# A change to a kernel

A Trainium2 kernel in raw Bass. Each change is traced through the code before it is run; then its result is given, and at the end why.

## The inputs

From the reference program:

~~~python
D_MODEL = 1024
BATCH = 1
SEQ = 512
DEPTH = 2
GRID_W = 64
CTX_LEN = 256
EPS = 1e-6
LN_EPS = 64e-5
MIX_W = D_MODEL
CHUNK = 128
A_GROUPS = 4
A_WIDTH = MIX_W // 2
A_GDIM = A_WIDTH // A_GROUPS
B_HEAD = 64
B_WIDTH = MIX_W // 2
B_HEADS = B_WIDTH // B_HEAD
DECAY_LORA = 64
AAA_LORA = 64
GATE_LORA = 128
C_WIDTH = MIX_W
C_HEADS = 4
C_HEAD = C_WIDTH // C_HEADS
QKV_BLOCK = 4
C_CHUNK = 128
D_FF = 2816
N_EVEN = (DEPTH + 1) // 2
N_ODD = DEPTH // 2
AB_IN = 2 * A_WIDTH + 3 * B_WIDTH + 2 * DECAY_LORA + 2 * AAA_LORA + GATE_LORA
C_IN = 2 * C_WIDTH + 4 * C_HEADS
_first_inputs = first_inputs
_narrow_inputs = first_inputs
DN_HEADS = 4
DN_DK = 128
DN_DV = 128
DN_QK = DN_HEADS * DN_DK
DN_V = DN_HEADS * DN_DV
DN_CONV = 5
CHUNK_2 = 64
N_DIR = 2
CF_WIDTH = 512
CF_CONV = 31
N_BRANCH = 2
D_IN = sum(SIZES)
_drawn_inputs = setup_inputs
def setup_inputs(seed=0):
    out = dict(first_inputs(seed))
    for name, value in second_inputs(seed + 1).items():
        if name != "x":
            out[name + "_2"] = value
    return out
def setup_inputs(seed=0):
    import zlib
    import numpy as np
    out = dict(_drawn_inputs(seed))
    spreads = {}
    factors = {'dn_norm_w_2': 3.445,
     'cf_conv_b_2': 8.0,
     'cf_ln_w_2': 5.789,
     'cf_ln_b_2': 8.0,
     'gate_b_2': 8.0}
    for name, (base, spread) in spreads.items():
        noise = np.random.default_rng([zlib.crc32(name.encode()), seed]).standard_normal(out[name].shape)
        drawn = base * np.exp(spread * noise) if base else spread * noise
        out[name] = __import__('jax').numpy.asarray(drawn.astype(out[name].dtype))
    for name, factor in factors.items():
        out[name] = (out[name] * factor).astype(out[name].dtype)
    return out
~~~

## The kernel

This version passes the check below. Parts that the changes do not touch are left out, as marked.

~~~python
from contextlib import ExitStack, contextmanager
import math
import concourse.bass as bass
from concourse import mybir
F32 = mybir.dt.float32
F32R = mybir.dt.float32r
ALU = mybir.AluOpType
ACT = mybir.ActivationFunctionType
AX = mybir.AxisListType.X
P = 128
D = 1024
KD = D // P
CTX, LAT = 256, 512
# ... lines 14 to 18 left out
RC = 64
RDECAY = math.exp(-0.5)
MC = 128
# ... lines 22 to 34 left out
def rwkv_constants():
# ... lines 36 to 43 left out
    for d in range(2):
        strict = (s < t) if d == 0 else (s > t)
        for lv in range(6):
            w = 1 << lv
# ... lines 48 to 51 left out
def delta_constants():
# ... lines 53 to 62 left out
    for d in range(2):
        strict = (s < t) if d == 0 else (s > t)
        for lv in range(7):
            w = 1 << lv
# ... lines 67 to 83 left out
        if who.turn is None or self not in who.per:
# ... lines 85 to 114 left out
def build(nc, A, out, ctx):
    SIGNALS.clear()
    V, S, G, M = nc.vector, nc.scalar, nc.gpsimd, nc.tensor
# ... lines 118 to 124 left out
    def parts_at(name, n, before=0):
# ... lines 126 to 159 left out
    arena = sb("arena", ARENA)
    psum = [ctx.enter_context(nc.psum_tensor(f"bank{i}", [P, 512], F32)) for i in range(8)]
    class Room:
        def __init__(self, at=0, end=ARENA, where=arena):
# ... lines 164 to 168 left out
    def cols(name, at=0, n=1):
# ... lines 170 to 186 left out
    dve_step = signal("dve_step")
# ... lines 188 to 203 left out
    def link(e, step, ins):
        ins.then_inc(step.sem, 1)
        e.wait_ge(step)
# ... lines 207 to 224 left out
    def split_pool(pool, n, high, start):
# ... lines 226 to 228 left out
        def one(j):
# ... lines 230 to 234 left out
            G.tensor_tensor(ring_low[slot][:, :], w, wh.bitcast(F32), ALU.subtract).then_inc(split_ready.sem, 1)
# ... lines 236 to 262 left out
    def part(t, at=0):
# ... lines 264 to 328 left out
        at = (i * KD + k) * 2 + (seg[0] == 0)
        return modv[:, at:at + 1]
    def split_dve(dve, segs, high, ready):
        lo, hi = segs[0][0], segs[-1][0] + segs[-1][1]
        for k in range(KD):
# ... lines 334 to 336 left out
            V.tensor_tensor(hlT[:, k, lo:hi], h, hh.bitcast(F32), ALU.subtract)
# ... lines 338 to 400 left out
    def ada_dve(dve):
        dve.wait_ge(prod)
        link(dve, dve_step, V.tensor_tensor(mods[:, :].rearrange("p (n s) -> p n s", s=2),
                                            psum[7][:, 0:192].rearrange("p (n s) -> p n s", s=2),
                                            cols("ada_b", 0, 96).unsqueeze(2).to_broadcast([P, 96, 2]), ALU.add))
    def modv_dve(dve, layer):
        mod = mods[:, 96 * layer:96 * layer + 96].rearrange("p (i k s) -> p i k s", i=6, s=2)
        mv = modv[:, :].rearrange("p (i k s) -> p i k s", i=6, s=2)
        for a, pre, post in ((0, "mix_pre", "mix_post"), (3, "ffn_pre", "ffn_post")):
            wpre = cols(pre, 8 * layer, 8).unsqueeze(2).to_broadcast([P, 8, 2])
            wpost = cols(post, 8 * layer, 8).unsqueeze(2).to_broadcast([P, 8, 2])
# ... lines 412 to 437 left out
    level_mask = [[rcons[:, RC * (4 + 6 * d + lv):RC * (5 + 6 * d + lv)] for lv in range(6)] for d in range(2)]
# ... lines 439 to 441 left out
        at = (0 if seg[0] == 0 else CTX + 1) + tap
# ... lines 443 to 539 left out
    def spatial_dve(dve):
# ... lines 541 to 547 left out
        V.tensor_tensor(groups(vtok), groups(vtok), vstat[:, 0:24].unsqueeze(2).to_broadcast([P, 24, P]),
                        ALU.mult).then_inc(made.sem, 1)
        for g in range(4):
            dve.wait_ge(prod)
            for seg in BOTH:
                n = seg[1] // P
                z = vsq_flat[:, seg[0]:seg[0] + seg[1]]
                ins = V.scalar_tensor_tensor(z.rearrange("p (n t) -> p n t", n=n),
                                             bank_of(g % 2, seg).rearrange("p (n t) -> p n t", n=n), cols("a_gv", g),
                                             bs_rep[:, P * g:P * g + P].unsqueeze(1).to_broadcast([P, n, P]),
# ... lines 558 to 583 left out
    def lora_act(act):
        for kind, d, j in LORA:
            act.wait_ge(prod_act)
            for seg in BOTH:
# ... lines 588 to 590 left out
                elif kind == 0:
# ... lines 592 to 630 left out
    def four(bank, at=0):
# ... lines 632 to 637 left out
    def rwkv_pe(pe):
        B = [[psum[4 * d + i] for i in range(4)] for d in range(2)]
        for i in range(NCH):
# ... lines 641 to 657 left out
            for lv in range(1, 6):
                for d in range(2):
                    pe.wait_ge(made)
                    p = four(B[d][0])
                    each_head(lambda j: p[:, j, :], lambda j: LM[d][lv % 2][:, j, :],
                              lambda j: XX[d][:, 0, j, :]).then_inc(prod_act.sem, 1)
                for d in range(2):
                    pe.wait_ge(made_act)
                    dx, dt = four(B[d][1]), four(B[d][1], 256)
                    if lv < 5:
# ... lines 668 to 697 left out
    def rwkv_act(act):
        B = [[psum[4 * d + i] for i in range(4)] for d in range(2)]
        for i in range(NCH):
# ... lines 701 to 711 left out
            for lv in range(1, 6):
# ... lines 713 to 721 left out
    def rwkv_dve(dve):
        B = [[psum[4 * d + i] for i in range(4)] for d in range(2)]
        eye = ident64.unsqueeze(1).to_broadcast([P, 4, RC])
# ... lines 725 to 727 left out
        for i in range(NCH):
# ... lines 729 to 737 left out
            for d in range(2):
                dve.wait_ge(prod)
                level = lambda lv: level_mask[d][lv].unsqueeze(1).to_broadcast([P, 4, RC])
                mask = order_mask[d].unsqueeze(1).to_broadcast([P, 4, 2, RC])
                banks = [B[d][a][:, :].rearrange("p (j a t) -> p j a t", j=4, a=2) for a in range(2)]
                link(dve, dve_step, V.tensor_tensor(SC[d][0], banks[0], mask, ALU.mult))
                link(dve, dve_step, V.tensor_tensor(LM[d][0], SC[d][0][:, :, 0, :], level(0), ALU.mult))
                V.tensor_tensor(SC[d][1], banks[1], mask, ALU.mult)
                V.scalar_tensor_tensor(XX[d][:, 1], LM[d][0], -1.0, eye, ALU.mult, ALU.add).then_inc(made.sem, 1)
            for d in range(2):
                level = lambda lv: level_mask[d][lv].unsqueeze(1).to_broadcast([P, 4, RC])
                V.tensor_tensor(LM[d][1], SC[d][0][:, :, 0, :], level(1), ALU.mult)
                dve.wait_ge(prod)
                V.scalar_tensor_tensor(XX[d][:, 0], four(B[d][0]), -1.0, eye, ALU.mult, ALU.add).then_inc(made.sem, 1)
            for lv in range(1, 6):
                for d in range(2):
                    level = lambda lv: level_mask[d][lv].unsqueeze(1).to_broadcast([P, 4, RC])
                    if lv < 5:
                        V.tensor_tensor(LM[d][(lv + 1) % 2], SC[d][0][:, :, 0, :], level(lv + 1), ALU.mult)
                    dve.wait_ge(prod)
                    p = B[d][1][:, :].rearrange("p (a j t) -> p a j t", a=2, j=4)
                    if lv < 5:
                        V.tensor_tensor(XX[d], XX[d], p, ALU.subtract).then_inc(made.sem, 1)
                    else:
                        V.tensor_tensor(XX[d][:, 1], XX[d][:, 1], p[:, 1], ALU.subtract).then_inc(made.sem, 1)
            for d in range(2):
# ... lines 764 to 766 left out
                V.tensor_tensor(ST[d], ST[d], PCOL[d].unsqueeze(2).to_broadcast([P, 4, RC]), ALU.mult)
# ... lines 768 to 800 left out
    def rwkv_out_dve(dve):
# ... lines 802 to 810 left out
        spread = lambda a: ystat[:, a:a + 48].unsqueeze(2).to_broadcast([P, 48, RC])
        link(dve, dve_step, V.tensor_tensor(y, y, spread(0), ALU.subtract))
# ... lines 813 to 857 left out
    froom.at = HH_FFN
# ... lines 859 to 893 left out
    def ffn_dve(dve, layer, segs):
# ... lines 895 to 900 left out
        with dve.repeat(KF // 2, {tile_read: 4, dve_step: 18, gelu_ready: 2}) as t:
            for q in range(2):
                w = lambda dy, dx: vec[:, bass.ds(t * 2 + (COL["ffn_conv"] + KF * (9 * layer + 3 * dy + dx) + q), 1)]
                dve.wait_ge(tile_read, 2)
                for n, (dy, dx) in enumerate(taps):
                    for seg in segs:
# ... lines 907 to 909 left out
                        elif dy == 1:
# ... lines 911 to 926 left out
    NL = LAT // MC
# ... lines 928 to 931 left out
    hacc = mroom.take(NL * D).rearrange("p (c f) -> p c f", c=NL)
# ... lines 933 to 947 left out
    rows = Room(0, NL * D, flat(hacc))
# ... lines 949 to 1000 left out
    def mlstm_mid_pe(pe):
# ... lines 1002 to 1025 left out
        for u in range(8):
            row = 32 * (u // 4) + u % 4
            ins = M.matmul(psum[7][:, 6 * u:6 * u + 6], ident[0:64, row:row + 1].to_broadcast([64, P]),
# ... lines 1029 to 1059 left out
    def mlstm_mid_dve(dve):
# ... lines 1061 to 1068 left out
        def weights(n):
            for a in range(3):
                ins = V.tensor_tensor(bdm[n % 2][:, P * a:P * a + P].rearrange("p (g o) -> p g o", o=4),
                                      bdw[:, a, n, :].unsqueeze(1).to_broadcast([P, 32, 4]),
# ... lines 1073 to 1079 left out
        link(dve, dve_step, V.scalar_tensor_tensor(RB[r, :], RX[r, :], 0.0, RW[r, :], ALU.min, ALU.subtract))
# ... lines 1081 to 1088 left out
        link(dve, dve_step, V.tensor_tensor(RA[r, :], RA[r, :], RB[r, :], ALU.subtract))
# ... lines 1090 to 1109 left out
        per = lambda at: mrow[r, at:at + 6].unsqueeze(2).to_broadcast([64, NC6, P])
        link(dve, dve_step, V.tensor_tensor(chunks(RW), chunks(RK), per(0), ALU.subtract))
        link(dve, dve_step, V.tensor_tensor(RX[r, :], RB[r, :], RK[r, :], ALU.add))
        link(dve, dve_step, V.tensor_tensor(mrow[r, 12:18], mrow[r, 6:12], mrow[r, 0:6], ALU.subtract))
        link(dve, dve_step, V.tensor_copy(RM[r, :], RK[r, :]))
        V.tensor_tensor(chunks(RK), chunks(RA), per(6), ALU.subtract).then_inc(to_act.sem, 1)
# ... lines 1116 to 1122 left out
    def mlstm_scan_pe(pe):
        def first(u):
# ... lines 1125 to 1129 left out
            M.matmul(b[:, P:2 * P], ident[0:64, row:row + 1].to_broadcast([64, P]), RM[0:64, P * c:P * c + P],
# ... lines 1131 to 1188 left out
    def mlstm_scan_dve(dve):
        seen = set()
        def first(u):
# ... lines 1192 to 1196 left out
            V.tensor_tensor(tb[u % 2], b[:, P:2 * P], neg128[d], ALU.subtract).then_inc(to_act.sem, 1)
# ... lines 1198 to 1232 left out
    def mlstm_out_pe(pe):
        pe.wait_ge(made)
        for n in range(KD):
            if n >= 2:
                pe.wait_ge(bonus_read)
            for c in range(NL):
# ... lines 1239 to 1247 left out
    def mlstm_out_dve(dve):
        h4 = hacc.rearrange("p c (h v) -> p (c h) v", h=4)
        sq = flat(vtk)[:, 0:NL * D].rearrange("p (m v) -> p m v", v=256)
# ... lines 1251 to 1255 left out
        V.tensor_tensor(h4, h4, mstat.unsqueeze(2).to_broadcast([P, 16, 256]), ALU.mult).then_inc(made.sem, 1)
# ... lines 1257 to 1265 left out
    qkvT = half(12)
    zaT = half(4)
    ktok, vtok2, oacc = (droom.take(NL * 512).rearrange("p (c h v) -> p c h v", c=NL, h=4) for _ in range(3))
# ... lines 1269 to 1271 left out
    lev_d = [[dmask[:, P * (4 + 7 * d + lv):P * (5 + 7 * d + lv)] for lv in range(7)] for d in range(2)]
    wab = droom.take(KD * 16).rearrange("p (k n) -> p k n", k=KD)
    alog = droom.take(16)
    cols4 = lambda: droom.take(32).rearrange("p (c m) -> p c m", c=NL)
    gl, beta, gx, Gc, Gt, eG, kdc, dl = (cols4() for _ in range(8))
# ... lines 1277 to 1285 left out
    AT, LT, PMd, RHd, STd, KDC, QD, DM, LMd0, LMd1, XD, XTd = ([f4() for _ in range(2)] for _ in range(12))
# ... lines 1287 to 1291 left out
    ccT = qkvT[:, 0:4, :]
    cfsq = qkvT[:, 4:8, :]
# ... lines 1294 to 1308 left out
    def delta_split_dve(dve, high, low):
        for k in range(KD):
            dve.wait_ge(to_dve)
            ins = V.tensor_tensor(low(k), hT[:, k, CTX:T], high[:, k, :].bitcast(F32), ALU.subtract)
        return ins
    def delta_in_pe(pe, l):
        block_starts["delta", l] = pe.items
        loaded(pe, 12 + 2 * l)
        for c in range(NL):
# ... lines 1318 to 1322 left out
    def delta_in_act(act, l):
        act.wait_ge(to_act)
        link(act, act_step, S.activation(gl, gx, ACT.Abs))
        link(act, act_step, S.activation(gl, gl, ACT.Exp, scale=-1.0))
        S.activation(gl, gl, ACT.Ln, bias=ones[:, 0:1]).then_inc(to_dve.sem, 1)
        link(act, act_step, S.activation(alog[:, 0:8], alog[:, 0:8], ACT.Exp))
        S.activation(beta, psum[6][:, 0:64].rearrange("p (c a m) -> p c a m", c=NL, a=2)[:, :, 1, :], ACT.Sigmoid)\
            .then_inc(to_dve.sem, 1)
        for i in range(13):
# ... lines 1332 to 1336 left out
            if i:
                act.wait_ge(to_act)
                S.activation(qkvT[:, i - 1, :], qkvT[:, i - 1, :], ACT.Silu)
        tiles_act(act, 4, lambda i, p: S.activation(zaT[:, i, :], bank_of(p, LATENT[0]), ACT.Silu), loop=False)
    def delta_in_dve(dve, l):
# ... lines 1342 to 1346 left out
        V.tensor_tensor(gx, psum[6][:, 0:64].rearrange("p (c a m) -> p c a m", c=NL, a=2)[:, :, 0, :],
                        alog[:, 8:16].unsqueeze(1).to_broadcast([P, NL, 8]), ALU.add).then_inc(to_act.sem, 1)
        dve.wait_ge(to_dve, 2)
        link(dve, dve_step, V.scalar_tensor_tensor(gl, gx, 0.0, gl, ALU.max, ALU.add))
        link(dve, dve_step, V.scalar_tensor_tensor(gl, gl, -1.0, alog[:, 0:8].unsqueeze(1).to_broadcast([P, NL, 8]),
                                                   ALU.mult, ALU.mult))
        for i in range(12):
            dve.wait_ge(tile_read)
            w = lambda tap: cols("qkv_conv", 12 * (5 * l + tap) + i)
            y = qkvT[:, i, :]
# ... lines 1357 to 1370 left out
    def delta_norm_act(act):
        for r in range(2):
            if r:
                act.wait_ge(to_act)
            S.activation(sqb, flat(qkvT)[:, 2048 * r:2048 * r + 2048], ACT.Square).then_inc(sq_ready.sem, 1)
            act.wait_ge(ms_ready)
            S.activation(msb, msb, ACT.Sqrt).then_inc(root_ready.sem, 1)
    def delta_norm_dve(dve):
        for r in range(2):
# ... lines 1380 to 1389 left out
            t = flat(qkvT)[:, 2048 * r:2048 * r + 2048]
            link(dve, dve_step, V.tensor_tensor(t, t, msb, ALU.mult))
    def delta_turn_pe(pe):
        for c in range(NL):
            for a in range(2):
                for h in range(4):
                    ins = M.matmul(psum[2 * c + a][:, P * h:P * h + P], qkvT[:, 4 + 4 * a + h, P * c:P * c + P], ident,
                                   start=True, stop=True)
            ins.then_inc(prod_act.sem, 1)
        pe.wait_ge(made_act)
        for c in range(NL):
            for d in range(2):
                at = 8 * c + 4 * d
                M.matmul(psum[0][:, at:at + 4], incl_d[d], gl[:, c, 4 * d:4 * d + 4], start=True, stop=True)
                ins = M.matmul(psum[0][:, 64 + at:64 + at + 4], ones, gl[:, c, 4 * d:4 * d + 4], start=True, stop=True)
        ins.then_inc(prod.sem, 1)
    def delta_turn_act(act):
        for c in range(NL):
            act.wait_ge(prod_act)
            b = 2 * c
            ins = S.activation(ktok[:, c], psum[b][:, :].rearrange("p (h v) -> p h v", h=4), ACT.Identity)
            if c == 0:
                ins.then_inc(made_act.sem, 1)
            S.activation(vtok2[:, c], psum[b + 1][:, :].rearrange("p (h v) -> p h v", h=4), ACT.Identity)
        act.wait_ge(to_act)
        link(act, act_step, S.activation(eG, Gc, ACT.Exp))
        link(act, act_step, S.activation(kdc, kdc, ACT.Exp))
        link(act, act_step, S.activation(dl, Gt, ACT.Exp))
    def delta_turn_dve(dve):
        dve.wait_ge(prod)
        link(dve, dve_step, V.tensor_copy(Gc, psum[0][:, 0:32].rearrange("p (c m) -> p c m", c=NL)))
        link(dve, dve_step, V.tensor_copy(Gt, psum[0][:, 64:96].rearrange("p (c m) -> p c m", c=NL)))
        V.tensor_tensor(kdc, Gt, Gc, ALU.subtract).then_inc(to_act.sem, 1)
        link(dve, dve_step, V.tensor_scalar(gx, Gc, -1.0, None, ALU.mult))
        for d in range(2):
            V.memset(STd[d], 0.0)
    def head_mm(dst, lhs, rhs, start=True, stop=True):
        for h in range(4):
            ins = M.matmul(dst[:, P * h:P * h + P], lhs(h), rhs(h), start=start, stop=stop)
        return ins
    def delta_scan_pe(pe):
        B = [[psum[4 * d + i] for i in range(4)] for d in range(2)]
        for i in range(NL):
            for d in range(2):
                c = i if d == 0 else NL - 1 - i
                at = slice(P * c, P * c + P)
                kc, qc = (lambda h: qkvT[:, 4 + h, at]), (lambda h: qkvT[:, h, at])
                if i:
                    pe.wait_ge(delta_through)
                head_mm(B[d][0], lambda h: gl[:, c, 4 * d + h:4 * d + h + 1].to_broadcast([P, P]), lambda h: incl_d[d])\
                    .then_inc(prod_act.sem, 1)
                head_mm(B[d][1], kc, kc)
                head_mm(B[d][2], kc, qc).then_inc(prod.sem, 1)
                head_mm(B[d][3], kc, lambda h: STd[d][:, h, :]).then_inc(prod.sem, 1)
            for lv in range(7):
                for d in range(2):
                    pe.wait_ge(made, 2 if d and lv > 1 else 1)
                    ins = head_mm(B[d][0], lambda h: LMd[d][lv % 2][:, h, :],
                                  (lambda h: ident) if lv == 0 else (lambda h: XD[d][:, h, :]))
                    ins.then_inc((prod if lv == 0 else prod_act).sem, 1)
                if lv == 0:
                    continue
                for d in range(2):
                    pe.wait_ge(made_act)
                    if d and lv > 1:
                        pe.wait_ge(made)
                    if lv < 6:
                        head_mm(B[d][1], lambda h: XTd[d][:, h, :], lambda h: PMd[d][:, h, :]).then_inc(prod.sem, 1)
                    head_mm(B[d][2], lambda h: PMd[d][:, h, :], lambda h: XTd[d][:, h, :]).then_inc(prod.sem, 1)
            for d in range(2):
                pe.wait_ge(made)
                head_mm(B[d][3], lambda h: XTd[d][:, h, :], lambda h: RHd[d][:, h, :]).then_inc(prod.sem, 1)
            for d in range(2):
                pe.wait_ge(made)
                for h in range(4):
                    hs = slice(P * h, P * h + P)
                    M.matmul(B[d][0][:, hs], QD[d][:, h, :], STd[d][:, h, :], start=True, stop=False)
                    ins = M.matmul(B[d][0][:, hs], AT[d][:, h, :], RHd[d][:, h, :], start=False, stop=True)
                head_mm(B[d][1], lambda h: KDC[d][:, h, :], lambda h: RHd[d][:, h, :]).then_inc(prod.sem, 1)
        delta_through.skip(pe, 2)
    def delta_scan_act(act):
# ... lines 1471 to 1481 stand in the diff
                ins.then_inc(to_dve.sem, 1)
            for lv in range(1, 7):
                for d in range(2):
                    act.wait_ge(prod_act)
                    S.activation(PMd[d], B[d][0][:, :].rearrange("p (h t) -> p h t", h=4), ACT.Identity)\
                        .then_inc(made_act.sem, 1)
    def delta_scan_dve(dve):
        B = [[psum[4 * d + i][:, :].rearrange("p (h t) -> p h t", h=4) for i in range(4)] for d in range(2)]
        eye = ident.unsqueeze(1).to_broadcast([P, 4, P])
        every = lambda t, c, d: t[:, c, 4 * d:4 * d + 4].unsqueeze(2).to_broadcast([P, 4, P])
        came = set()
        for i in range(NL):
            for d in range(2):
                c = i if d == 0 else NL - 1 - i
                at = slice(P * c, P * c + P)
                level = lambda lv: lev_d[d][lv].unsqueeze(1).to_broadcast([P, 4, P])
# ... lines 1498 to 1514 stand in the diff
                    if lv < 6:
                        V.tensor_tensor(LMd[d][(lv + 1) % 2], LT[d], level(lv + 1), ALU.mult)
                    dve.wait_ge(prod)
                    if lv == 0:
                        V.scalar_tensor_tensor(XD[d], B[d][0], -1.0, eye, ALU.mult, ALU.add).then_inc(made.sem, 1)
                        continue
                    if lv < 6:
# ... lines 1522 to 1527 stand in the diff
                V.tensor_tensor(RHd[d], B[d][3], every(beta, c, d), ALU.mult).then_inc(made.sem, 1)
            for d in range(2):
                c = i if d == 0 else NL - 1 - i
                dve.wait_ge(prod)
                link(dve, dve_step, V.tensor_tensor(STd[d], STd[d], every(dl, c, d), ALU.mult))
                V.tensor_tensor(STd[d], STd[d], B[d][1], ALU.add)
                if c in came:
                    ins = V.tensor_tensor(oacc[:, c], oacc[:, c], B[d][0], ALU.add)
                else:
                    came.add(c)
                    ins = V.tensor_copy(oacc[:, c], B[d][0])
                link(dve, delta_through, ins)
    def branch_pe(pe, l):
        block_starts["branch", l] = pe.items
        pe.wait_ge(made)
        split_product_pe(pe, 28, wh_d, part(hh_b, CTX), part(hlT), LATENT)
    def branch_act(act, l):
        delta_split_act(act, False, hh_b)
        for i in range(4):
            act.wait_ge(item_done)
            if i >= 2:
                act.wait_ge(val_used)
            S.activation(sgb[i % 2], bank_of(act.tiles % 2, LATENT[0]), ACT.Sigmoid).then_inc(tile_read.sem, 1)
            act.wait_ge(item_done)
            S.activation(vbb[i % 2], bank_of((act.tiles + 1) % 2, LATENT[0]), ACT.Identity).then_inc(tile_read.sem, 1)
            act.tiles += 2
        val_used.skip(act, 2)
        tiles_act(act, 4, lambda i, p: S.activation(zbT[:, i, :], bank_of(p, LATENT[0]), ACT.Silu), loop=False)
        tiles_act(act, 16, lambda i, p: S.activation(gatesT[:, i, :], bank_of(p, LATENT[0]), ACT.Sigmoid,
                                                     bias=cols("gate_b", 16 * l + i)), loop=False)
    def branch_dve(dve, l):
        delta_split_dve(dve, hh_b, lambda k: hlT[:, k, CTX:T]).then_inc(made.sem, 1)
        for q in range(4):
            V.memset(cpad[q][:, 0:15], 0.0)
            link(dve, dve_step, V.memset(cpad[q][:, LAT + 15:LAT + 30], 0.0))
        for i in range(4):
            dve.wait_ge(tile_read, 2)
            ins = V.tensor_tensor(cpad[i][:, 15:15 + LAT], sgb[i % 2], vbb[i % 2], ALU.mult)
            link(dve, val_used, ins)
            y = ccT[:, i, :]
            w = lambda tap: cols("cf_conv", 4 * (31 * l + tap) + i)
            link(dve, dve_step, V.tensor_scalar(y, cpad[i][:, 0:LAT], w(0), cols("cf_conv_b", 4 * l + i),
                                                ALU.mult, ALU.add))
            for tap in range(1, 31):
                link(dve, dve_step, V.scalar_tensor_tensor(y, cpad[i][:, tap:tap + LAT], w(tap), y, ALU.mult, ALU.add))
        tile_read.skip(dve, 20)
    blocks_before = []
    joined = signal("joined")
    ymixT = qkvT[:, 4:12, :]
    osq = broom.take(4 * LAT)
    t2b = [sgb[0], sgb[1]]
    def join_pe(pe):
        for j in range(4):
            ins = M.matmul(psum[4][:, :], ones, ccT[:, j, :], start=(j == 0), stop=(j == 3))
        ins.then_inc(prod.sem, 1)
        pe.wait_ge(sq_ready)
        for j in range(4):
            ins = M.matmul(psum[5][:, :], ones, cfsq[:, j, :], start=(j == 0), stop=(j == 3))
        ins.then_inc(sum_ready.sem, 1)
        pe.wait_ge(made)
        for h in range(4):
            for c in range(NL):
                ins = M.matmul(psum[h][:, P * c:P * c + P], oacc[:, c, h, :], ident, start=True, stop=True)
            ins.then_inc(prod.sem, 1)
        pe.wait_ge(made)
        blocks_before.append(pe.items)
        for n in range(KD):
            slot = pe.items % SLOTS
            if n >= 2:
                pe.wait_ge(joined)
            pe.wait_ge(landed[slot], 16)
            for b, src in enumerate((zaT, ccT)):
                for k in range(4):
                    ins = M.matmul(psum[2 * (n % 2) + b][:, :], ring[slot][:, P * (4 * b + k):P * (4 * b + k) + P],
                                   src[:, k, :], start=(k == 0), stop=(k == 3))
            ins.then_inc(item_done.sem, 1)
            pe.items += 1
        joined.skip(pe, 2)
        pe.wait_ge(made)
        for n in range(KD):
# ... lines 1608 to 1629 left out
    def join_dve(dve, l):
# ... lines 1631 to 1634 left out
        spread = mean.unsqueeze(1).to_broadcast([P, 4, LAT])
        ins = V.tensor_tensor(ccT, ccT, spread, ALU.subtract)
# ... lines 1637 to 1645 left out
        V.tensor_tensor(o, o, dstat.unsqueeze(2).to_broadcast([P, 16, P]), ALU.mult).then_inc(made.sem, 1)
# ... lines 1647 to 2011 left out
~~~

## The check

Each version is built for the chip and then run in the instruction-level simulator with its race detector on. The run must end, and the outputs must be finite and agree with the reference within bounds. A version can fail by a data race, a semaphore race, a deadlock, NaN or inf, wrong values, a read of memory that it has not written, or a refusal by the build. The simulator fills memory that was never written with NaN and refuses most reads of bytes that still belong to an earlier tile.

## Change 1, to the kernel above

~~~diff
--- before.py
+++ after.py
@@ -1471,11 +1471,12 @@
         B = [[psum[4 * d + i] for i in range(4)] for d in range(2)]
         for i in range(NL):
             for d in range(2):
-                c = i if d == 0 else NL - 1 - i
                 act.wait_ge(prod_act)
                 S.activation(QD[d], B[d][0][:, :].rearrange("p (h t) -> p h t", h=4), ACT.Exp)
                 S.activation(DM[d], B[d][0][:, :].rearrange("p (h t) -> p h t", h=4), ACT.Identity)\
                     .then_inc(to_dve.sem, 1)
+            for d in range(2):
+                c = i if d == 0 else NL - 1 - i
                 act.wait_ge(to_act)
                 for h in range(4):
                     ins = S.activation(DM[d][:, h, :], DM[d][:, h, :], ACT.Exp, bias=gx[:, c, 4 * d + h:4 * d + h + 1])
@@ -1498,17 +1499,16 @@
                 dve.wait_ge(to_dve)
                 V.tensor_tensor(DM[d], DM[d], neg_d[d].unsqueeze(1).to_broadcast([P, 4, P]), ALU.add)\
                     .then_inc(to_act.sem, 1)
-                V.tensor_tensor(QD[d], QD[d], qkvT[:, 0:4, at], ALU.mult)
-                V.tensor_tensor(KDC[d], ktok[:, c], every(kdc, c, d), ALU.mult)
+            for d in range(2):
+                c = i if d == 0 else NL - 1 - i
+                level = lambda lv: lev_d[d][lv].unsqueeze(1).to_broadcast([P, 4, P])
                 dve.wait_ge(prod, 2)
-                link(dve, dve_step, V.tensor_tensor(RHd[d], B[d][3], every(eG, c, d), ALU.mult))
-                link(dve, dve_step, V.tensor_tensor(RHd[d], vtok2[:, c], RHd[d], ALU.subtract))
                 dve.wait_ge(to_dve)
                 link(dve, dve_step, V.tensor_tensor(LT[d], B[d][1], DM[d], ALU.mult))
                 link(dve, dve_step, V.tensor_tensor(LT[d], LT[d], every(beta, c, d), ALU.mult))
-                V.tensor_tensor(AT[d], B[d][2], DM[d], ALU.mult)
                 link(dve, dve_step, V.tensor_tensor(LMd[d][0], LT[d], level(0), ALU.mult))
                 V.scalar_tensor_tensor(XTd[d], LMd[d][0], -1.0, eye, ALU.mult, ALU.add).then_inc(made.sem, 1)
+                V.tensor_tensor(AT[d], B[d][2], DM[d], ALU.mult)
             for lv in range(7):
                 for d in range(2):
                     level = lambda lv: lev_d[d][lv].unsqueeze(1).to_broadcast([P, 4, P])
@@ -1522,6 +1522,15 @@
                         V.tensor_tensor(XD[d], XD[d], B[d][1], ALU.subtract).then_inc(made.sem, 1)
                         dve.wait_ge(prod)
                     V.tensor_tensor(XTd[d], XTd[d], B[d][2], ALU.subtract).then_inc(made.sem, 1)
+                    c = i if d == 0 else NL - 1 - i
+                    if lv == 1:
+                        V.tensor_tensor(QD[d], QD[d], qkvT[:, 0:4, P * c:P * c + P], ALU.mult)
+                    elif lv == 2:
+                        V.tensor_tensor(KDC[d], ktok[:, c], every(kdc, c, d), ALU.mult)
+                    elif lv == 3:
+                        V.tensor_tensor(RHd[d], B[d][3], every(eG, c, d), ALU.mult)
+                    elif lv == 5:
+                        V.tensor_tensor(RHd[d], vtok2[:, c], RHd[d], ALU.subtract)
             for d in range(2):
                 c = i if d == 0 else NL - 1 - i
                 dve.wait_ge(prod)
~~~

### Trace

1. The diff, hunk by hunk.
 - `delta_scan_act`: one `d` loop becomes two. The first does QD[d] = Exp and DM[d] = Identity from B[d][0], with a to_dve increment. The second waits to_act, does the four Exp calls on DM[d] with bias gx, and increments to_dve (the line after the hunk). `c` moves to the second loop.
 - `delta_scan_dve`, front: the DM + neg_d addition for both d comes first, and a second `d` loop holds `wait_ge(prod, 2)`, `wait_ge(to_dve)`, LT, LMd[d][0] and XTd. QD, KDC and two RHd operations leave, with two dve_step links. AT moves behind the made increment.
 - Level loop: after the XTd update, QD at lv 1, KDC at lv 2, RHd = B[d][3]*eG at lv 3, RHd = vtok2 - RHd at lv 5. `c` is recomputed there.

2. to_dve and to_act by hand for i = 0. ScalarE increments to_dve at DM[0] (1), DM[1] (2), exp of DM[0] (3), exp of DM[1] (4). VectorE waits 1 before `DM[0] + neg`, 2 before `DM[1] + neg`, 3 before LT[0], 4 before LT[1]. VectorE increments to_act 1 and 2, and ScalarE waits 1 and 2 in its second loop. `ins.then_inc(to_dve.sem, 1)` is indented inside the `for d` body, so it fires once per d. Each signal has one producer in this block, and both sides changed to the same order. At i = 3 the same four and two counts repeat. The counts match.

3. Can the new order lock up? ScalarE now needs both prod_act increments before its first to_act wait. TensorE gives the one for d = 1 after d = 0's four head_mm groups, and its only waits there are `pe.wait_ge(delta_through)` for i > 0. VectorE posts both delta_through increments at the end of trip i-1, before anything of trip i. TensorE then blocks on `made`, which comes from XTd[0], after to_dve 3 and prod 2. Nothing in that chain leads back to TensorE's later work. No cycle.

4. prod. TensorE gives prod 1, 2 for d = 0 (B[0][2], B[0][3]) and 3, 4 for d = 1. VectorE takes two, then two, as before. The `DM + neg` operations read no PSUM, so moving them in front of the prod waits is harmless. LT[d] reads B[d][1], whose matmuls precede the B[d][2] increment; TensorE matmuls complete in program order by the Trainium skill's TensorE page. Closed by `dve.wait_ge(prod, 2)`.

5. AT behind the made increment: can TensorE overwrite B[d][2] while AT reads it? Number made within a trip: XTd[0] 1, XTd[1] 2, lv-0 XD[0] 3, XD[1] 4. AT[0] is issued between 1 and 2, AT[1] between 2 and 3. TensorE's lv 0 writes B[0][0] at made 1 and B[1][0] at made 2, other banks. At lv 1 the first loop takes made 3 and 4 and writes B[d][0] again. Only the second loop writes B[d][1] and B[d][2], after made 4. Increment 3 belongs to XD[0], issued after both AT operations on the strict FIFO VectorE queue, and an increment attached to an engine instruction fires on completion. AT's reads are finished by then, and no two engines meet in a bank. DM[d] as AT's other input was waited for by to_dve 3 or 4, and ScalarE next writes DM in trip i+1, behind prod_act that follows delta_through.

6. B[d][0] reuse: TensorE's lv-0 write at made 1 must follow ScalarE's two reads of B[0][0]. made 1 follows to_dve 3, which is later on ScalarE than those reads. For d = 1, made 2 follows to_dve 4. Holds.

7. QD at lv 1. ScalarE wrote it before the to_dve increment of DM[d], which VectorE has waited for. qkvT[:, 0:4, 128c:128c+128] is [128, 4, 128], matching QD[d]. TensorE reads QD only in the final loop, behind made from the beta-scaled RHd, issued much later. The previous trip's TensorE read of QD precedes that trip's last prod, which VectorE waited for. Trip i+1's ScalarE write sits behind prod_act after delta_through, so after the lv-1 multiply. No race.

8. KDC at lv 2: ktok, and kdc through `every(kdc, c, d)`, use the recomputed `c`; for d = 1, i = 0 it is 3, as in the other loops. The first TensorE read of KDC follows the final made. The last read of the previous trip precedes that trip's closing prod.

9. RHd, the riskiest move: the link between its two operations is gone. The Trainium skill (VectorE page) warns that back-to-back same-engine read-after-write can be stale, so a real order is needed. RHd[1] is written at the very end of lv 3, after the XTd[1] increment, so that increment does not cover it. The next VectorE increment is XD[0] at lv 4. TensorE's first lv-5 wait takes it (`pe.wait_ge(made)` for d = 0), gives prod_act, ScalarE copies PMd[0] and gives made_act, TensorE writes B[0][1] and gives prod, and VectorE at lv 5, d = 0 waits that prod. So VectorE has waited on something later than RHd[1]'s write before either lv-5 subtraction. RHd[0] was written earlier still.

10. Check that the TensorE counts in step 9 are right. lv 1 gives made 5 XD[0], 6 XTd[0], 7 XD[1], 8 XTd[1]. lv 2 on TensorE: d = 0 takes 5, d = 1 takes two, to 7, and the second loop's d = 1 takes 8. The pattern adds four per level, so lv 5's first wait is 17, which is lv 4's XD[0] (lv 1: 5, lv 2: 9, lv 3: 13, lv 4: 17). Agreed. The new operations carry no made increment.

11. B[d][3] now stays live until lv 3. The level loop writes only B[d][0], B[d][1] and B[d][2]. B[d][3] is rewritten after the level loop, behind made of lv-6 XTd, issued after the lv-3 read and the lv-5 write of RHd. ScalarE touches only B[d][0]. TensorE's read of RHd there is covered by the same wait. The lv-3 write of RHd follows TensorE's reads in the previous trip, as that trip's closing prod was waited for.

12. Conditions and operands. lv 0 takes `continue`, so the added branches see lv 1 to 6, and 1, 2, 3, 5 each occur once per d. At lv 6 nothing is added. RHd at lv 3 has one PSUM input and one SBUF input, the rest are SBUF; all span 128 partitions from 0. The arithmetic keeps its order: eG product, subtraction from vtok2, later the inverse product and beta. `level` is redefined in the second loop; `at` is no longer needed there. XTd still follows a linked LMd[d][0].

13. Removed links only reduce dve_step increments, each paired with its own wait inside `link`; this scan is unrolled Python, with no repeat count to adjust. The `signal` class body is left out, but every wait printed keeps its partner.

14. Weighing: no fault was found. The riskiest new access is the lv-5 read of RHd[1], closed by the prod wait at lv 5 that descends from lv 4's XD[0] increment. The next is AT's late read of B[d][2], closed by TensorE's made waits 3 and 4 before lv 1's writes. The forecast is that the version passes with the same values.

Verdict before the run: it passes the check (chance of passing: 94 in 100).

### Result

The version passed the check.

## Why change 1 passed

A near version failed with a data race:

~~~text
RaceCondition: Single-core race (core 0)
READ(arena) without proper synchronization with prior op WRITE(arena) which is DVE instruction #2154, but this READ is only synchronized with DVE instructions through #2153.
Prior Instruction I-18526 : DVE TensorTensor out=[dt.float32@arena_set+21408:[[34512, 128], [1, 512]]] in=[dt.float32@bank7_set:[[512, 128], [1, 512]], dt.float32@arena_set+16972:[[34512, 128], [1, 4], [0, 128]]] op=AluOpType.mult 
Current Instruction I-18538 : DVE TensorTensor out=[dt.float32@arena_set+21408:[[34512, 128], [1, 512]]] in=[dt.float32@arena_set+11776:[[34512, 128], [1, 512]], dt.float32@arena_set+21408:[[34512, 128], [1, 512]]] op=AluOpType.subtract 
~~~

From that version to this one:

~~~diff
--- before.py
+++ after.py
@@ -1530,5 +1530,5 @@
                     elif lv == 3:
                         V.tensor_tensor(RHd[d], B[d][3], every(eG, c, d), ALU.mult)
-                    elif lv == 4:
+                    elif lv == 5:
                         V.tensor_tensor(RHd[d], vtok2[:, c], RHd[d], ALU.subtract)
             for d in range(2):
~~~

The place most easily broken is the unlinked pair on `RHd[1]`. The version writes it at lv 3 with `V.tensor_tensor(RHd[d], B[d][3], every(eG, c, d), ALU.mult)`, after the lv-3 `made` increment of `XTd[1]`, and reads it in the subtraction without a `link`.

What keeps it right is `elif lv == 5:`. Numbering `made` within a trip, lv 3 gives 13 to 16 and lv 4 gives 17 to 20. TensorE's products for lv 4 consume `made` only through 16, the `XTd[1]` update just before the `RHd[1]` write. Its first lv-5 wait takes 17, from `XD[0]` at lv 4. That passes through `prod_act`, ScalarE's `PMd[0]` copy, `made_act` and `prod` to VectorE before either lv-5 subtraction.

The near version subtracted at `elif lv == 4:`. Its message names the write from bank7, which is `B[1][3]`, as instruction #2154 and says the read is synchronized only through #2153. That fits 16 being the `XTd[1]` update directly in front. The deciding rule, that a VectorE read after a VectorE write needs a wait or an explicit drain covering the write, also with other VectorE operations in between, is enforced by the message; the VectorE skill page warns only of the back-to-back case.

On a chip. No chip run of this version is shown, and a pass in the simulator leaves that open.

The trace in hindsight. The forecast was right. Step 9 decided it, with step 10's recount: lv 5's first `made` wait is 17, lv 4's `XD[0]`, issued after the `RHd[1]` write. Recounting from the code confirms four increments per level from lv 1 to lv 5 and TensorE's consumption through 16 at lv 4.

The near version's message confirms step 9's remark that the `XTd[1]` increment does not cover the write. The pass settles, for the simulator, the late `AT` read, the doubled ScalarE loops and the long life of `B[d][3]`. No step's verdict rested on left-out lines; step 13 only notes that the `signal` class is unseen.

To carry over. When unlinked VectorE operations are spread over the levels of a loop that carries other engines' handshakes, count which increment the consumer's wait descends from, and check that it was issued after the producing write rather than just before it.
